# A change to a kernel

A Trainium2 kernel in Tile for eight cores. Each change is traced through the code before it is run; then its result is given, and at the end why.

## The inputs

From the reference program:

~~~python
D_MODEL = 1024
BATCH = 1
SEQ = 256
DEPTH = 2
GRID_W = 64
CTX_LEN = 256
N_GROUPS = 4
GROUP_W = D_MODEL // 4
MIX_W = 4 * GROUP_W
SUB_W = GROUP_W // N_GROUPS
CHUNK = 128
POOL_WINDOWS = (2, 4, 8, 16)
MLA_HEADS = 4
QK_NOPE = 64
QK_ROPE = 32
V_HEAD = 64
QK_HEAD = QK_NOPE + QK_ROPE
Q_LORA = 3 * D_MODEL // 16
KV_LORA = D_MODEL // 8
ROPE_BASE = 10000.0
Q_BLOCK = 128
D_FF = 7 * D_MODEL // 2
N_EXPERTS = 8
TOP_K = 2
N_ADA = 6
EPS = 1e-6
N_DENSE = (DEPTH + 1) // 2
N_MOE = DEPTH // 2
OFF_A = 0
OFF_B = OFF_A + 2 * GROUP_W
OFF_CQ = OFF_B + GROUP_W
OFF_CKV = OFF_CQ + Q_LORA
OFF_CKR = OFF_CKV + KV_LORA
OFF_D = OFF_CKR + QK_ROPE
IN_W = OFF_D + GROUP_W
kernel_name = 'hybrid_parallel_groups_dit_block'
_drawn_inputs = setup_float32
def setup_float32(seed: int = 0) -> dict:
    key = jax.random.key(0)
    ks = iter(jax.random.split(key, 40))
    def nrm(shape, scale):
        return jax.random.normal(next(ks), shape, jnp.float32) * scale
    def gain(shape, noise=0.02):
        return 1.0 + nrm(shape, noise)
    D = D_MODEL
    return {
        'x': nrm((BATCH, SEQ, D), 1.0),
        'c': nrm((BATCH, D), 1.0),
        'ctx': nrm((BATCH, CTX_LEN, D), 1.0),
        'c_ctx': nrm((D,), 1.0),
        'ada_w': nrm((DEPTH, D, N_ADA * D), 0.5 * D ** -0.5),
        'ada_b': nrm((DEPTH, N_ADA * D), 0.02),
        'norm1_g': gain((DEPTH, D)),
        'w_in': nrm((DEPTH, D, IN_W), D ** -0.5),
        'gmlp_norm_g': gain((DEPTH, GROUP_W)),
        'spatial_w': nrm((DEPTH, N_GROUPS, CHUNK, CHUNK), CHUNK ** -0.5),
        'spatial_b': gain((DEPTH, N_GROUPS, CHUNK)),
        'pool_w': nrm((DEPTH, N_GROUPS, SUB_W, SUB_W), SUB_W ** -0.5),
        'pool_scale': gain((DEPTH, GROUP_W), 0.1),
        'q_norm_g': gain((DEPTH, Q_LORA)),
        'w_uq': nrm((DEPTH, Q_LORA, MLA_HEADS * QK_HEAD), Q_LORA ** -0.5),
        'kv_norm_g': gain((DEPTH, KV_LORA)),
        'w_ukv': nrm((DEPTH, KV_LORA, MLA_HEADS * (QK_NOPE + V_HEAD)), KV_LORA ** -0.5),
        'qk_q_g': gain((DEPTH, QK_HEAD)),
        'qk_k_g': gain((DEPTH, QK_HEAD)),
        'fourier_w': nrm((DEPTH, GROUP_W, GROUP_W), GROUP_W ** -0.5),
        'w_out': nrm((DEPTH, MIX_W, D), MIX_W ** -0.5),
        'norm2_g': gain((DEPTH, D)),
        'ffn_w_gate': nrm((N_DENSE, D, D_FF), D ** -0.5),
        'ffn_w_up': nrm((N_DENSE, D, D_FF), D ** -0.5),
        'ffn_w_down': nrm((N_DENSE, D_FF, D), D_FF ** -0.5),
        'router_w': nrm((N_MOE, D, N_EXPERTS), D ** -0.5),
        'moe_w_gate': nrm((N_MOE, N_EXPERTS, D, D_FF), D ** -0.5),
        'moe_w_up': nrm((N_MOE, N_EXPERTS, D, D_FF), D ** -0.5),
        'moe_w_down': nrm((N_MOE, N_EXPERTS, D_FF, D), D_FF ** -0.5),
    }
def setup_float32(seed=0):
    import zlib
    import numpy as np
    out = dict(_drawn_inputs(seed))
    spreads = {}
    factors = {'ctx': 5.045,
     'norm1_g': 4.306,
     'gmlp_norm_g': 8.0,
     'spatial_b': 8.0,
     'pool_scale': 2.672,
     'q_norm_g': 8.0,
     'kv_norm_g': 8.0,
     'qk_q_g': 8.0,
     'qk_k_g': 8.0,
     'norm2_g': 3.465}
    for name, (base, spread) in spreads.items():
        noise = np.random.default_rng([zlib.crc32(name.encode()), seed]).standard_normal(out[name].shape)
        drawn = base * np.exp(spread * noise) if base else spread * noise
        out[name] = jnp.asarray(drawn.astype(out[name].dtype))
    for name, factor in factors.items():
        out[name] = (out[name] * factor).astype(out[name].dtype)
    return out
def setup_inputs():
    return {k: jnp.asarray(v).astype(jnp.bfloat16) for k, v in setup_float32(0).items()}
~~~

## The kernel

This version passes the check below. Parts that the changes do not touch are left out, as marked.

~~~python
import numpy as np
import concourse.bass as bass
from concourse import mybir
from concourse.kernels.custom_comms.mesh import (
    tile_mesh_allgather_device,
    tile_mesh_alltoall_device,
    tile_mesh_reducescatter_device,
)
F32 = mybir.dt.float32
F16 = mybir.dt.float16
BF16 = mybir.dt.bfloat16
AF = mybir.ActivationFunctionType
ALU = mybir.AluOpType
AX = mybir.AxisListType
GROUPS = [list(range(8))]
EPS = 1e-6
D = 1024
KC = 8
# ... lines 19 to 42 left out
def host_tables():
    L = 256
# ... lines 45 to 48 left out
    for r in range(8):
        a, g = r // 4, r % 4
        w = (2, 4, 8, 16)[g]
        lo = np.clip(t - w // 2, 0, L)
        hi = np.clip(t - w // 2 + w, 0, L)
# ... lines 54 to 60 left out
    cc = np.stack([np.cos(angc) / 8.0, -np.sin(angc) / 8.0], 1)
# ... lines 62 to 65 left out
    S = np.concatenate([-np.sin(ra)[:, :, None], np.sin(ra)[:, :, None]], 2).reshape(L, 32)
# ... lines 67 to 92 left out
    pair = ((m_[:, None] // 64 == m_[None] // 64) & (m_[:, None] % 16 == m_[None] % 16)).astype(np.float16)
# ... lines 94 to 105 left out
    return dict(
        t1=t1.astype(np.float16), t2=t2.astype(np.float16),
        selp=selp, tri=tri.astype(np.float16), iota=iota.astype(np.float16),
        pair=pair,
        i16=np.eye(128, dtype=np.float16),
    )
def kernel(tc, ins, outs):
# ... lines 113 to 119 left out
    with contextlib.ExitStack() as es:
# ... lines 121 to 123 left out
        mx = mx_cm.__enter__()
# ... lines 125 to 127 left out
        def sm(shape, dt=F32, name="sm"):
            return ps.tile(shape, dt, tag="sm", name=name)
# ... lines 130 to 135 left out
        es.enter_context(tc.manual_schedule(engines={mybir.EngineType.SP, mybir.EngineType.Pool}))
# ... lines 137 to 140 left out
        i16 = cp.tile([128, 128], F16, name="i16")
# ... lines 142 to 149 left out
        for s, nm in enumerate(("x", "ctx")):
            src = ins[nm][0]
# ... lines 152 to 159 left out
        def load_wi(l):
            wi[l] = mx.tile([128, KC, NW], BF16, name=f"wi{l}", tag="wi")
            win = ins["w_in"][l].rearrange("(k p) n -> p k n", p=128)
            dma(out=wi[l][:, :, OCQ:OKR + 32], in_=win[:, :, OFF_CQ:OFF_D])
        def load_mixer(l):
            win = ins["w_in"][l].rearrange("(k p) n -> p k n", p=128)
            dma(out=wi[l][:, :, OV:OV + 256], in_=win[:, :, 256:512])
            dma(out=wi[l][:, :, OU:OU + 64], in_=win[:, :, bass.ds(grp * 64, 64)])
            uq[l] = mx.tile([128, 2, 128], BF16, name=f"uq{l}", tag="uq")
            dma(out=uq[l][:, 0, 0:96], in_=ins["w_uq"][l, 0:128, :])
            dma(out=uq[l][0:64, 1, 0:96], in_=ins["w_uq"][l, 128:192, :])
            ukv[l] = mx.tile([128, 128], BF16, name=f"ukv{l}", tag="ukv")
            dma(out=ukv[l][:], in_=ins["w_ukv"][l])
            dma(out=wi[l][:, :, OZ:OZ + 64], in_=win[:, :, bass.ds(grp * 64 + OFF_B, 64)])
            dma(out=wi[l][:, :, OZ + 64:OZ + 128], in_=win[:, :, bass.ds(grp * 64 + OFF_D, 64)])
# ... lines 175 to 207 left out
        def gate(ap):
            n = ngate[0]
            ngate[0] += 1
            dma(out=gsc[0:1, n * 4:n * 4 + 1] if ap.dtype == F16 else gsf[0:1, n:n + 1], in_=ap)
        mh = cp.tile([128, 16], F32, name="mh")
# ... lines 213 to 221 left out
        pt = sm([128, 16], F16, name="cT")
# ... lines 223 to 225 left out
        i16bf = cp.tile([128, 128], BF16, name="i16bf")
        nc.vector.tensor_copy(i16bf[:], i16[:])
        pt = sm([128, 44], BF16, name="nT")
# ... lines 229 to 246 left out
        def ada_send(l, sb2, during=None):
            adaR[l] = cp.tile([96, 128], F32, name=f"adaR{l}")
            with tc.collective(replica_groups=GROUPS, shared_outs=[adaR[l][:]], sems=1) as cc:
                cc.remote_dma_broadcast_einops(adaR[l][:], sb2[:], remote_sem=cc.sems[0], repeat="R p f -> S (R p) f")
                if during:
                    during()
                cc.wait_inc(cc.sems[0], 16, acquire=[adaR[l][:]])
        def ada_fin(l):
            adaH[l] = cp.tile([96, 128], F16, name=f"adaH{l}")
            nc.vector.tensor_copy(adaH[l][:], adaR[l][:])
            pt3 = sm([128, 96], name="ada_t3")
            nc.tensor.transpose(pt3[:], adaR[l][:], i32[0:96, 0:96])
            adaT[l] = cp.tile([128, 48, 2], F32, name=f"adaT{l}")
            nc.vector.tensor_copy(adaT[l][:].rearrange("p a b -> p (a b)"), pt3[:])
# ... lines 261 to 273 left out
        xo = []
        for s, nm in enumerate(("x", "ctx")):
            xo.append(mx.tile([128, 256], BF16, name=f"xo{s}"))
# ... lines 277 to 281 left out
        pair = mx.tile([128, 128], F32, name="pair")
# ... lines 283 to 306 left out
        pre = pre_cm.__enter__()
# ... lines 308 to 310 left out
        def mod_vectors(l):
            for w, (sh, sc) in enumerate(((0, 1), (3, 4))):
                for s in range(2):
                    A = cp.tile([128, KC], F32, name=f"A{l}{w}{s}")
                    nc.vector.scalar_tensor_tensor(out=A[:], in0=adaT[l][:, sc * 8:sc * 8 + 8, s], scalar=1.0, in1=ng[:, w, l, :], op0=ALU.add, op1=ALU.mult)
                    modA[l, w, s] = (A, adaT[l][:, sh * 8:sh * 8 + 8, s])
# ... lines 317 to 324 left out
        def gate_bcast(l, i):
            for s in range(2 if l == 0 else 1):
                gb[l, i, s] = mx.tile([128, D], F16, name=f"gb{l}{i}{s}", tag=f"gb{s}")
                bcast_rows(l, (2, 5)[i], s, 128, gb[l, i, s][:])
# ... lines 329 to 353 left out
        for k in range(KC):
# ... lines 355 to 357 left out
            for s in range(2):
                A, B = modA[0, 0, s]
# ... lines 360 to 384 left out
        def prep_tr(l):
            pt = sm([128, 128], BF16, name="wspT")
            nc.tensor.transpose(pt[:], wsp[l][:], i16bf[:])
            wspT = mx.tile([128, 128], BF16, name=f"wspT{l}")
            nc.vector.tensor_copy(wspT[:], pt[:])
            pt = sm([128, 2, 64], BF16, name="fwT")
            for c in range(2):
                nc.tensor.transpose(pt[:, c, :], fw[l][:, c * 128:(c + 1) * 128], i16bf[0:64, 0:64])
            fwT = mx.tile([128, 2, 64], BF16, name=f"fwT{l}")
            nc.vector.tensor_copy(fwT[:], pt[:])
            prep[l] = prep[l] + (wspT, fwT)
        def prep_out(l):
            wspT, fwT = prep[l][3:5]
            w1 = w1t[l]
            pt = bigp()
            for h in range(2):
                for c in range(2):
                    nc.tensor.matmul(pt[h][64:128, :], fwT[:, c, :], wod[l][:, c, h * 512:(h + 1) * 512], start=(c == 0), stop=(c == 1))
            nc.scalar.copy(w1[64:128, 0:512], pt[0][64:128, :])
            nc.scalar.copy(w1[64:128, 512:1024], pt[1][64:128, :])
            prep[l] = prep[l] + (w1,)
# ... lines 406 to 411 left out
        def mixer_body(l, hT, S, part):
# ... lines 413 to 415 left out
            T = S * 128
            V_, A_, G_, M_ = nc.vector, nc.scalar, nc.gpsimd, nc.tensor
# ... lines 418 to 438 left out
            pss = sm([128, 16], name="pss")
            for i in range(4):
                M_.matmul(pss[:, i:i + 1], sqkv[:, i * 128:(i + 1) * 128], oneb[:], start=True, stop=True)
            if l == 0:
                prep_tr(0)
            w8 = wk.tile([128, 2, 4], F32, name="w8")
            V_.tensor_scalar(out=w8[:], in0=pss[:, 0:4].unsqueeze(1).broadcast_to([128, 2, 4]), scalar1=1.0 / 128, scalar2=EPS, op0=ALU.mult, op1=ALU.add)
            r8 = wk.tile([128, 2, 4], F32, name="r8")
            G_.tensor_tensor(out=r8[:].rearrange("p a b -> p (a b)"), in0=w8[:].rearrange("p a b -> p (a b)"), in1=mhp[:], op=ALU.pow)
            sqk = wk.tile([96, 512], BF16, name="sqk")
            A_.activation(sqk[:], pX[0:96, :], AF.Square)
            kg = wk.tile([128, 512], F16, name="kg")
            V_.tensor_tensor(out=kg[:], in0=pX[:], in1=kCS[:], op=ALU.mult)
            pcq = sm([128, 2, T], name="pcq")
            kmm(v3(pcq[:, 0, :]), (OCQ, OCQ + 128), h_own)
            kmm(v3(pcq[0:64, 1, :]), (OCQ + 128, OCQ + 192), h_own)
            for i in range(4):
                M_.matmul(pss[:, 4 + 2 * i:6 + 2 * i], sqk[:, i * 128:(i + 1) * 128], sel2, start=True, stop=True)
            cqT = wk.tile([128, 2, 256], F16, name="cqT")
            A_.activation(cqT[:, 0, 0:T], pcq[:, 0, :], AF.Copy, scale=gc[:, 1:2])
            A_.activation(cqT[0:64, 1, 0:T], pcq[0:64, 1, :], AF.Copy, scale=gc[0:64, 2:3])
            sqc = wk.tile([128, 2, 256], BF16, name="sqc")
            A_.activation(sqc[:, 0, 0:T], pcq[:, 0, :], AF.Square)
            A_.activation(sqc[0:64, 1, 0:T], pcq[0:64, 1, :], AF.Square)
            ssk = pss[:, 4:12].rearrange("p (i j) -> p i j", j=2)
            y4 = wk.tile([128, 4], F32, name="y4")
            V_.scalar_tensor_tensor(out=y4[:], in0=ssk[:, :, 1], scalar=96 * EPS, in1=w8[:, 0, :], op0=ALU.add, op1=ALU.mult)
            V_.tensor_tensor(out=y4[:], in0=y4[:], in1=ssk[:, :, 0], op=ALU.add)
            a4 = wk.tile([128, 4], F32, name="a4")
            G_.tensor_tensor(out=a4[:], in0=y4[:], in1=mhp[:, 0:4], op=ALU.pow)
            pu = sm([64, T], name="pu_")
            kmm(v3(pu[:]), (OU, OU + 64), h_own)
            pq = sm([128, T], name="pq")
            M_.matmul(pq[:], uq[l][:, 0, :], cqT[:, 0, 0:T], start=True, stop=False)
            M_.matmul(pq[:], uq[l][0:64, 1, :], cqT[0:64, 1, 0:T], start=False, stop=True)
            sqq = wk.tile([96, 256], BF16, name="sqq")
            A_.activation(sqq[:, 0:T], pq[0:96, :], AF.Square)
            qg = wk.tile([128, 256], F16, name="qg")
            V_.tensor_tensor(out=qg[:, 0:T], in0=pq[:], in1=qCS[:, 0:T], op=ALU.mult)
            ab = wk.tile([128, 2, 4], F16, name="ab")
            V_.tensor_copy(ab[:, 0, :], a4[:])
            V_.tensor_tensor(out=ab[:, 1, :], in0=a4[:], in1=r8[:, 1, :], op=ALU.mult)
            pBC = sm([128, 4, 128], name="pBC")
            for i in range(4):
                M_.matmul(pBC[0:64, i, :], ab[:, 0, i:i + 1].broadcast_to([128, 64]), i16[:], start=True, stop=True)
                M_.matmul(pBC[64:128, i, :], ab[:, 1, i:i + 1].broadcast_to([128, 64]), i16[:], start=True, stop=True)
            pqa = sm([128, T], name="pqa")
            M_.matmul(pqa[:], dup, qg[:, 0:T], start=True, stop=True)
            qa = wk.tile([128, 256], F16, name="qa")
            A_.copy(qa[:, 0:T], pqa[:])
            kT = wk.tile([128, 512], F16, name="kT")
            V_.tensor_tensor(out=kT[:], in0=kg[:], in1=pBC[:].rearrange("p a b -> p (a b)"), op=ALU.mult)
            for s in own:
                M_.matmul(pss[:, 12 + s:13 + s], sqc[:, 0, s * 128:(s + 1) * 128], oneb[:], start=True, stop=False)
                M_.matmul(pss[:, 12 + s:13 + s], sqc[0:64, 1, s * 128:(s + 1) * 128], oneb[0:64], start=False, stop=True)
                M_.matmul(pss[:, 14 + s:15 + s], sqq[:, s * 128:(s + 1) * 128], oneb[0:96], start=True, stop=True)
            y6 = wk.tile([128, 2, 2], F32, name="y6")
            V_.tensor_scalar(out=y6[:, 1, 0:S], in0=pss[:, 12:12 + S], scalar1=EPS / 192, scalar2=EPS * EPS, op0=ALU.mult, op1=ALU.add)
            V_.scalar_tensor_tensor(out=y6[:, 0, 0:S], in0=pss[:, 14:14 + S], scalar=1.0 / 96, in1=y6[:, 1, 0:S], op0=ALU.mult, op1=ALU.add)
            rq = wk.tile([128, 2, 2], F32, name="rq")
            G_.tensor_tensor(out=rq[:, 0, 0:S], in0=y6[:, 0, 0:S], in1=mhp[:, 0:S], op=ALU.pow)
            uT = wk.tile([64, 256], F32, name="uT")
            A_.activation(uT[:, 0:T], pu[:], AF.Gelu_apprx_tanh)
# ... lines 502 to 507 left out
            for s in own:
                pS = sm([128, 512], name="pS")
                nk, off = (512, 0) if s == 0 else (256, 256)
                M_.matmul(pS[:, 0:nk], qa[:, s * 128:(s + 1) * 128], kT[:, off:512], start=True, stop=True)
                V_.reduce_max(mxv[:, s:s + 1], pS[:, 0:nk], axis=AX.X)
                V_.tensor_scalar(out=nb_[:, s:s + 1], in0=mxv[:, s:s + 1], scalar1=rq[:, 0, s:s + 1], scalar2=-1.0, op0=ALU.mult, op1=ALU.mult)
                A_.activation(P[:, s * 512:s * 512 + nk], pS[:, 0:nk], AF.Exp, bias=nb_[:, s:s + 1], scale=rq[:, 0, s:s + 1], accum_out=ls[:, s:s + 1])
            uv = wk.tile([128, 2, 256], F32, name="uv")
            ssv = wk.tile([128, 2], F32, name="ssv")
            jk = wk.tile([128, 256], BF16, name="jk")
            pvs = []
            for s in own:
                pv = sm([128, 256], name="pv")
                for k in range(KC):
                    M_.matmul(pv[:], hT[:, k, bass.ds(half * 128 + s * 256, 128)], W[:, k, OV:OV + 256], start=(k == 0), stop=(k == KC - 1))
                pvs.append(pv)
            pV = sm([128, 4, 64], name="pV")
            for i in range(4):
                M_.matmul(pV[:, i, :], kvT[:, i * 128:(i + 1) * 128], ukv[l][:, 64:128], start=True, stop=True)
            V = wk.tile([128, 4, 64], F16, name="V")
            V_.tensor_tensor(out=V[:], in0=pV[:], in1=r8[:, 0, :].unsqueeze(2).broadcast_to([128, 4, 64]), op=ALU.mult)
            V_.reciprocal(rl[:, 0:S], ls[:, 0:S])
            dgs = []
            for s in own:
                dg = wk.tile([128, 128], F16, name="dg", bufs=2)
                V_.tensor_scalar(out=dg[:], in0=i16[:], scalar1=rl[:, s:s + 1], scalar2=None, op0=ALU.mult)
                dgs.append(dg)
            pz = sm([128, 4, 128], name="pz")
            nz = 2 * S
            for i in range(nz):
                for k in range(KC):
                    M_.matmul(pz[:, i, :], hT[:, k, i * 128:(i + 1) * 128], W[:, k, OZ:OZ + 128], start=(k == 0), stop=(k == KC - 1))
            for s in own:
                A_.activation(uv[:, s, :], pvs[s][:], AF.Gelu_apprx_tanh)
                A_.activation(jk[:], uv[:, s, :], AF.Square, accum_out=ssv[:, s:s + 1])
            zt = wk.tile([128, 4, 128], F16, name="zt")
            A_.copy(zt[:, 0:nz], pz[:, 0:nz])
# ... lines 545 to 547 left out
            for s in own:
                n = 4 if s == 0 else 2
                pT = sm([128, 4, 128], name="pT")
                for j in range(n):
                    M_.matmul(pT[:, j, :], P[:, s * 512 + j * 128:s * 512 + (j + 1) * 128], dgs[s][:], start=True, stop=True)
                PT = wk.tile([128, 4, 128], F16, name="PT", bufs=2)
                V_.tensor_copy(PT[:, 0:n], pT[:, 0:n])
                PTs.append(PT)
            if l == 0:
                prep_out(0)
            wspT, w1 = prep[l][3], prep[l][5]
            yv = wk.tile([128, 2], F32, name="yv")
            V_.tensor_scalar(out=yv[:, 0:S], in0=ssv[:, 0:S], scalar1=1.0 / 256, scalar2=EPS, op0=ALU.mult, op1=ALU.add)
            G_.tensor_tensor(out=rq[:, 1, 0:S], in0=yv[:, 0:S], in1=mhp[:, 0:S], op=ALU.pow)
            dfs = []
            for s in own:
                pb_ = sm([128, 384], name="pbcs")
                for c in range(2):
                    M_.matmul(pb_[:], zt[:, 2 * s + c, :], bcs[:, c, :], start=(c == 0), stop=(c == 1))
                df = wk.tile([128, 384], F16, name="df", bufs=2)
                A_.copy(df[:], pb_[:])
                dfs.append(df)
            for s in own:
                ch = [0, 1, 2, 3] if s == 0 else [2, 3]
                pO = sm([128, 128], name="pO")
                for j, c in enumerate(ch):
                    M_.matmul(pO[64:128, :], V[:, c, :], PTs[s][:, j, :], start=(j == 0), stop=(j == len(ch) - 1))
                V_.tensor_copy(yT0[64:128, s, :], pO[64:128, :])
            vn = wk.tile([128, 2, 64], F16, name="vn")
            for s in own:
                V_.tensor_scalar(out=vn[:, s, :], in0=uv[:, s, bass.ds(grp * 64, 64)], scalar1=rq[:, 1, s:s + 1], scalar2=None, op0=ALU.mult)
            pm = sm([64, 2, 128], name="pmix")
            for s in own:
                M_.matmul(pm[:, s, :], vn[:, s, :], wspT[:], start=True, stop=True)
            p2s = []
            for s in own:
                p2 = sm([128, 128], name="yb")
                M_.matmul(p2[0:64, :], wpl[l][:], dfs[s][0:64, 0:128], start=True, stop=True)
                M_.matmul(p2[64:128, :], ccm[64:128, 0, :], dfs[s][64:128, 128:256], start=True, stop=False)
                M_.matmul(p2[64:128, :], ccm[64:128, 1, :], dfs[s][64:128, 256:384], start=False, stop=True)
                A_.activation(yT1[:, s, :], p2[:], AF.Copy, scale=gc[:, 5:6])
            mt = wk.tile([64, 2, 128], F32, name="mt")
            for s in own:
                V_.scalar_tensor_tensor(out=mt[:, s, :], in0=pm[:, s, :], scalar=gc[0:64, 6:7], in1=bsp[l][:], op0=ALU.mult, op1=ALU.add)
                V_.tensor_tensor(out=yT0[0:64, s, :], in0=mt[:, s, :], in1=uT[:, s * 128:(s + 1) * 128], op=ALU.mult)
            for s in own:
                G_.memset(part[s][:], 0.0)
            for s in own:
                pv = part[s][:].rearrange("p f n -> p (f n)")
                pt = bigp()
                for h in range(2):
                    hs = slice(h * 512, (h + 1) * 512)
                    M_.matmul(pt[h][:], yT1[:, s, :], w1[:, hs], start=True, stop=False)
                    M_.matmul(pt[h][:], yT0[:, s, :], wo0[l][:, hs], start=False, stop=True)
                    V_.tensor_tensor(out=pv[:, bass.ds(half * 1024 + h * 512, 512)], in0=pt[h][:], in1=gb[l, 0, s][:, h * 512:(h + 1) * 512], op=ALU.mult)
            table(AF.Silu)
            if l == 0:
                for i in (2, 0, 1, 3):
                    G_.memset(dns[i][0:64, 3, :], 0.0)
        def rs_own(part, T, name):
            r = cp.tile([T, D], F16, name=name, tag="rso")
            tile_mesh_reducescatter_device(tc, r[:], part[:], "R (S p) f n -> S (f p) n", sizes={"S": 8}, replica_groups=GROUPS)
            return r
        def resid(r, xo_, T, xn_):
            ss = wk.tile([64, 2], F32, name="nss")
            rs = wk.tile([64, 2], F32, name="nrs")
            junk = wk.tile([64, D], F16, name="njunk", tag="junk")
            for h in range(2):
                hs = slice(h * 512, (h + 1) * 512)
                nc.vector.tensor_tensor(out=xn_[0:T, hs], in0=r[0:T, hs], in1=xo_[:, hs], op=ALU.add)
                nc.scalar.activation(junk[0:T, hs], xn_[0:T, hs], AF.Square, accum_out=ss[0:T, h:h + 1])
            nc.vector.tensor_scalar(out=rs[0:T, 0:1], in0=ss[0:T, 0:1], scalar1=ss[0:T, 1:2], scalar2=EPS * D, op0=ALU.add, op1=ALU.add)
# ... lines 620 to 663 stand in the diff
        def to_feature(ag, T, l, w, o):
            for s in range(2):
                A, B = modA[l, w, s]
                for k in range(KC):
                    pt = sm([128, 256], F16, name="agT")
                    for f in range(2):
                        nc.tensor.transpose(pt[:, f * 128:(f + 1) * 128], ag[:, 2 * s + f, k * 128:(k + 1) * 128], i16[:])
                    modulate((k + s) % 2, o[:, k, s * 256:(s + 1) * 256], pt[:], A[:, k:k + 1], B[:, k:k + 1])
        def gate_up(gu, h, fT):
            sg = wk.tile([128, 4, 512], F16, name="sg")
            for i in range(4):
                pg = sm([128, 512], name="pg")
                for k in range(KC):
                    nc.tensor.matmul(pg[:], gu[:, k, i * 128:(i + 1) * 128], h[:, k, :], start=(k == 0), stop=(k == KC - 1))
                lo = (i - 1) % 4
                nc.scalar.activation(sg[64:128, lo, :], pg[0:64, :], AF.Silu)
                if i < 3:
                    nc.scalar.activation(sg[0:64, i, :], pg[64:128, :], AF.Silu)
                else:
                    nc.vector.tensor_tensor(out=fT[64:128, 3, :], in0=sg[64:128, 3, :], in1=pg[64:128, :], op=ALU.mult)
            for i in range(3):
                pu = sm([128, 512], name="pu")
                for k in range(KC):
                    nc.tensor.matmul(pu[:], gu[:, k, 512 + i * 128:512 + (i + 1) * 128], h[:, k, :], start=(k == 0), stop=(k == KC - 1))
                nc.vector.tensor_tensor(out=fT[:, i, :], in0=sg[:, i, :], in1=pu[:], op=ALU.mult)
        pre_cm.__exit__(None, None, None)
        part0 = [mx.tile([128, 2, D], F16, name=f"part0{s}", tag=f"part{s}") for s in range(2)]
        gate_bcast(0, 0)
        mix_cm = tc.sbuf_pool(name="mix0", bufs=1, reuse_waits="tile")
        wk = mix_cm.__enter__()
# ... lines 694 to 705 stand in the diff
        moe_w[1] = load_moe(1)
        ffn_cm = tc.sbuf_pool(name="ffn", bufs=1, reuse_waits="tile")
        wk = ffn_cm.__enter__()
        h2T = mx.tile([128, KC, 512], F16, name="h2T", tag="hT")
        to_feature(ag0, 64, 0, 1, h2T)
        fT = wk.tile([128, 4, 512], F16, name="fT")
        nc.gpsimd.memset(fT[0:64, 3, :], 0.0)
# ... lines 713 to 719 stand in the diff
                for h in range(2):
                    for c in range(4):
# ... lines 722 to 734 stand in the diff
        x1r = mx.tile([32, D], F32, name="x1r", tag="rcv0")
        for a in range(2):
            for h in range(4):
                dma(out=x1r[a * 16:(a + 1) * 16, h * 256:(h + 1) * 256], in_=xr[0][a * 64 + h * 16:a * 64 + h * 16 + 16, :])
        moe_w[2] = load_moe(2)
        moe_w[3] = load_moe(3)
        ng2 = mx.tile([32, D], BF16, name="ng2", tag="xo")
        dma(out=ng2[:], in_=ins["norm2_g"][1:2, :].broadcast_to([32, D]))
        rwt = cp.tile([128, KC, 8], BF16, name="rwt")
        dma(out=rwt[:], in_=ins["router_w"][0].rearrange("(k p) e -> p k e", p=128))
        selp = cp.tile([96, 128], F32, name="selp")
        dma(out=selp[:], in_=tabs["selp"][bass.ds(pid, 1)].rearrange("o p q -> (o p) q"))
        tri = cp.tile([128, 128], F16, name="tri")
        dma(out=tri[:], in_=tabs["tri"][:, :])
        iota = cp.tile([128, 513], F16, name="iota")
        dma(out=iota[:], in_=tabs["iota"][:, :])
        h3T = mx.tile([128, KC, 512], F16, name="h3T", tag="hT")
        to_feature(ag1, 64, 1, 0, h3T)
        part1 = mx.tile([128, 2, D], F16, name="part1", tag="part0")
        mix_cm = tc.sbuf_pool(name="mix1", bufs=1, reuse_waits="tile")
# ... lines 755 to 759 left out
        Abc = mx.tile([32, D], F16, name="Abc", tag="gb0")
        Bbc = mx.tile([32, D], F16, name="Bbc", tag="gb1")
        bcast_rows(1, 4, 0, 32, Abc[:])
        nc.vector.scalar_tensor_tensor(out=Abc[:], in0=Abc[:], scalar=1.0, in1=ng2[:], op0=ALU.add, op1=ALU.mult)
        bcast_rows(1, 3, 0, 32, Bbc[:])
        x3 = cp.tile([32, D], F32, name="x3")
        rs_ = resid(r2, x1r[:], 32, x3)
        hn = cp.tile([32, D], F16, name="hn")
        nc.vector.tensor_scalar(out=hn[:, 0:640], in0=x3[:, 0:640], scalar1=rs_, scalar2=None, op0=ALU.mult)
        nc.scalar.activation(hn[:, 640:1024], x3[:, 640:1024], AF.Copy, scale=rs_)
        hms = cp.tile([32, D], F16, name="hms")
        nc.vector.tensor_tensor(out=hms[:], in0=hn[:], in1=Abc[:], op=ALU.mult)
        pt = sm([128, KC, 32], F16, name="hoT")
        for k in range(KC):
            nc.tensor.transpose(pt[:, k, :], hn[:, k * 128:(k + 1) * 128], i16[0:32, 0:32])
        hoT = cp.tile([128, KC, 32], F16, name="hoT")
        A2, B2 = modA[1, 1, 0]
        nc.vector.tensor_tensor(out=hoT[:], in0=pt[:], in1=A2[:].unsqueeze(2).broadcast_to([128, KC, 32]), op=ALU.mult)
        nc.vector.tensor_tensor(out=hoT[:], in0=hoT[:], in1=B2.unsqueeze(2).broadcast_to([128, KC, 32]), op=ALU.add)
        nc.vector.tensor_tensor(out=hms[:], in0=hms[:], in1=Bbc[:], op=ALU.add)
        mx_cm.__exit__(None, None, None)
        mo = es.enter_context(tc.sbuf_pool(name="mo", bufs=1, reuse_waits="tile"))
        for i in (4, 5):
            gus.append(mo.tile([128, KC, 896], BF16, name=f"gu{i}"))
            dns.append(mo.tile([128, 4, D], BF16, name=f"dn{i}"))
        gate(r2[0:1, 0:1])
        load_moe(4, 1)
        hm = mo.tile([128, 2, D], F16, name="hm")
        rt = mo.tile([128, 2, 26], F16, name="rt")
        x3c = mo.tile([128, 2, 128], F32, name="x3c")
        pl = sm([32, 8], name="lg")
        for k in range(KC):
            nc.tensor.matmul(pl[:], hoT[:, k, :], rwt[:, k, :], start=(k == 0), stop=(k == KC - 1))
        lg = mo.tile([32, 8], F32, name="lg")
        m8 = mo.tile([32, 8], F32, name="m8")
        ro = mo.tile([32, 26], F16, name="ro")
        mk = mo.tile([32, 8], F32, name="mk")
        dd = mo.tile([32, 1], F32, name="dd")
        onesf = mo.tile([128, 8], F32, name="onesf")
        cs = mo.tile([32, 8], F32, name="cs")
        nc.vector.memset(onesf[:], 1.0)
        with tc.collective(replica_groups=GROUPS, shared_outs=[hm[:], rt[:], x3c[:]], sems=3) as cc:
            inc_h = cc.remote_dma_broadcast_einops(hm[:], hms[:], remote_sem=cc.sems[0], repeat="R (f q) n -> S (R q) f n", sizes={"q": 16})
            nc.vector.tensor_copy(lg[:], pl[:])
            nc.vector.max(m8[:], lg[:])
            nc.vector.tensor_scalar(out=mk[:], in0=lg[:], scalar1=m8[:, 1:2], scalar2=None, op0=ALU.is_ge)
            nc.vector.tensor_scalar(out=ro[:, 0:8], in0=lg[:], scalar1=m8[:, 0:1], scalar2=None, op0=ALU.is_ge)
            nc.vector.tensor_tensor(out=dd[:], in0=m8[:, 1:2], in1=m8[:, 0:1], op=ALU.subtract)
            nc.vector.tensor_tensor_scan(cs[:], onesf[0:32, 0:8], mk[:], 0.0, ALU.mult, ALU.add)
            nc.vector.tensor_tensor(out=ro[:, 8:16], in0=mk[:], in1=ro[:, 0:8], op=ALU.subtract)
            nc.vector.tensor_copy(ro[:, 24:25], dd[:])
            nc.vector.tensor_tensor(out=ro[:, 16:24], in0=cs[:], in1=mk[:], op=ALU.subtract)
            nc.vector.tensor_tensor(out=ro[:, 25:26], in0=dd[:], in1=ro[:, 24:25], op=ALU.subtract)
            inc_r = cc.remote_dma_broadcast_einops(rt[:], ro[:], remote_sem=cc.sems[1], repeat="R (f q) n -> S (R q) f n", sizes={"q": 16})
            inc_x = cc.remote_dma_broadcast_einops(x3c[:], x3[:], remote_sem=cc.sems[2], rearrange="R (f q) (S d) -> S (R q) f d", sizes={"q": 16})
            cc.wait_inc(cc.sems[1], inc_r, acquire=[rt[:]])
            cc.wait_inc(cc.sems[0], inc_h, acquire=[hm[:]])
            cc.wait_inc(cc.sems[2], inc_x, acquire=[x3c[:]])
        P = mo.tile([128, 8, 2, 256], BF16, name="Pe", tag="Pe")
        us = mo.tile([128, 3, 256], F16, name="us")
        nc.gpsimd.memset(us[:], 0.0)
        nc.scalar.activation(P[:, :, 0, 128:256], iota[:, 0:128].unsqueeze(1).broadcast_to([128, 8, 128]), AF.Copy, scale=0.0)
        fes = [mo.tile([128, 4, 256], BF16, name=f"fe{i}") for i in range(2)]
        sgs = [mo.tile([128, 4, 256], F16, name=f"sg{i}") for i in range(2)]
        for i in range(2):
            nc.vector.memset(fes[i][0:64, 3, :], 0.0)
            nc.scalar.activation(sgs[i][:], iota[:, 0:256].unsqueeze(1).broadcast_to([128, 4, 256]), AF.Copy, scale=0.0)
        nc.gpsimd.memset(dns[4][0:64, 3, :], 0.0)
        nc.gpsimd.memset(dns[5][0:64, 3, :], 0.0)
        gate(rt[0:1, 0, 0:1])
        moe_w[4] = load_moe(4, 2)
        moe_w[5] = load_moe(5)
        pt = sm([128, 128], name="g2p")
        nc.tensor.matmul(pt[:], selp[:], adaR[1][:], start=True, stop=True)
        g2c = mo.tile([128, 128], F32, name="g2c")
        nc.scalar.copy(g2c[:], pt[:])
        mm = mo.tile([128, 2, 8], F16, name="mm")
        nc.vector.tensor_tensor(out=mm[:], in0=rt[:, :, 0:8], in1=rt[:, :, 8:16], op=ALU.add)
        pp = sm([128, 6, 8], name="pos")
        T_, O_ = tri, ones
        def acc(dst, terms):
            for n, (a_, b_) in enumerate(terms):
                nc.tensor.matmul(dst, a_[:], b_, start=(n == 0), stop=(n == len(terms) - 1))
        lt = [rt[:, a, 16:24] for a in range(2)]
        acc(pp[:, 4, :], [(O_, mm[:, 0]), (O_, mm[:, 1])])
        acc(pp[:, 5, :], [(O_, lt[0]), (O_, lt[1])])
        acc(pp[:, 0, :], [(T_, mm[:, 0])])
        acc(pp[:, 1, :], [(O_, mm[:, 0]), (T_, mm[:, 1])])
        acc(pp[:, 2, :], [(T_, mm[:, 0]), (O_, lt[0]), (O_, lt[1])])
        acc(pp[:, 3, :], [(O_, mm[:, 0]), (T_, mm[:, 1]), (O_, lt[0]), (O_, lt[1])])
        pps = mo.tile([128, 6, 8], F32, name="pps")
        nc.vector.tensor_copy(pps[:], pp[:])
        pp = pps
        ci = mo.tile([1, 16], mybir.dt.int32, name="ci")
        nc.vector.tensor_scalar(out=ci[:, 0:8], in0=pp[0:1, 4, :], scalar1=8.0, scalar2=None, op0=ALU.max)
        nc.vector.tensor_copy(ci[:, 8:16], pp[0:1, 5, :])
        lm = mo.tile([128, 2, 8], F32, name="lm")
        nc.vector.scalar_tensor_tensor(out=lm[:], in0=pp[:, 0:2, :], scalar=1.0, in1=mm[:], op0=ALU.add, op1=ALU.mult)
# ... lines 858 to 863 left out
        pm_cm = tc.psum_pool(name="pm", bufs=1, reuse_waits="tile")
        pm_ = pm_cm.__enter__()
        banks = [pm_.tile([128, 4, 256], F32, name=f"pmb{i}") for i in range(4)]
        pk = mo.tile([128, 8, 768], F16, name="pk", tag="pk")
        why = "each count is clamped to at least 8 and at most every one of the 256 tokens picks an expert once; offsets sum to at most 512"
        def regs(eng, lo, n, mn, mx_):
            return nc.values_load_multi_w_load_instructions(ci[0:1, lo:lo + n], engines=[eng], min_val=mn, max_val=mx_, skip_runtime_bounds_check_because=why)[1]
# ... lines 871 to 888 left out
        def R(e):
# ... lines 890 to 893 left out
        def gatherX(e):
            shapes(e)
            XT = mo.tile([128, KC, 256], BF16, name="XT", tag="XT", bufs=3)
            for h in range(2):
                px = R(max(e - 1, 0))[2 + h]
                for k4 in range(4):
                    k = h * 4 + k4
                    for a in range(2):
                        nc.tensor.matmul(px[:, k4, :].shape_from_register(pe_s[e]), hm[:, a, k * 128:(k + 1) * 128], P[:, e, a, :].shape_from_register(pe_s[e]), start=(a == 0), stop=(a == 1))
                xo_ = XT[:, h * 4:h * 4 + 4, :]
# ... lines 904 to 907 left out
            return XT
        def gateup(e, XT):
            gu = moe_w[e][0]
            sr = pe_s[e]
            pg, pu = R(e)[0:2]
            fe, sg = fes[e % 2], sgs[e % 2]
            for i in range(4):
                for k in range(KC):
                    nc.tensor.matmul(pg[:, i, :].shape_from_register(sr), gu[:, k, i * 128:(i + 1) * 128], XT[:, k, :].shape_from_register(sr), start=(k == 0), stop=(k == KC - 1))
# ... lines 917 to 920 left out
            for i in range(3):
                for k in range(KC):
                    nc.tensor.matmul(pu[:, i, :].shape_from_register(sr), gu[:, k, 512 + i * 128:640 + i * 128], XT[:, k, :].shape_from_register(sr), start=(k == 0), stop=(k == KC - 1))
            nc.scalar.activation(us[:].shape_from_register(ac_s[e][0]), pu[:, 0:3, :].shape_from_register(ac_s[e][0]), AF.Copy)
            nc.vector.tensor_tensor(out=fe[:, 0:3, :], in0=sg[:, 0:3, :], in1=us[:], op=ALU.mult)
        def down(e):
            dn, fe, sr = moe_w[e][1], fes[e % 2], pe_s[e]
            for h in range(2):
                py = R(min(e + 1, 7))[2 * h]
# ... lines 930 to 933 left out
                if h == 0:
                    nc.scalar.copy(pk[:, 0:4, bass.ds(offA[e], 256)], py[:])
                else:
                    nc.vector.tensor_copy(pk[:, 4:8, bass.ds(offD[e], 256)], py[:])
        def zero(i):
            nc.scalar.activation(banks[i][:], iota[:, 0:256].unsqueeze(1).broadcast_to([128, 4, 256]), AF.Copy, scale=0.0)
        zero(0)
        zero(1)
        XT = {0: gatherX(0)}
# ... lines 943 to 946 left out
        gateup(0, XT[0])
        XT[1] = gatherX(1)
        sp = mo.tile([128, 2, 2, 8], F32, name="sp")
        s12 = mo.tile([128, 2, 2], F32, name="s12")
        gg = mo.tile([128, 2, 2], F32, name="gg")
        gd = mo.tile([128, 2, 2], F32, name="gd")
        eul = mo.tile([128, 4], F32, name="eul")
        nc.gpsimd.memset(eul[:, 0:2], float(np.e))
        nc.gpsimd.memset(eul[:, 2:4], -1.0)
        nc.gpsimd.tensor_tensor(out=gd[:, :, 0], in0=rt[:, :, 24], in1=rt[:, :, 25], op=ALU.add)
        nc.gpsimd.tensor_tensor(out=gd[:, :, 0], in0=eul[:, 0:2], in1=gd[:, :, 0], op=ALU.pow)
        nc.gpsimd.tensor_scalar(out=gd[:, :, 1], in0=gd[:, :, 0], scalar1=1.0, scalar2=None, op0=ALU.add)
        nc.gpsimd.tensor_tensor(out=gg[:, :, 0], in0=gd[:, :, 1], in1=eul[:, 2:4], op=ALU.pow)
        nc.gpsimd.tensor_tensor(out=gg[:, :, 1], in0=gd[:, :, 0], in1=gg[:, :, 0], op=ALU.mult)
        for w in range(2):
            nc.vector.tensor_tensor(out=sp[:, :, w, :], in0=pp[:, 2:4, :], in1=rt[:, :, w * 8:w * 8 + 8], op=ALU.mult)
        nc.vector.tensor_reduce(out=s12[:], in_=sp[:], axis=AX.X, op=ALU.add)
        PG = mo.tile([128, 2, 512], F16, name="PG")
        PG2 = mo.tile([128, 512], F16, name="PG2")
        for a in range(2):
            nc.gpsimd.tensor_scalar(out=PG[:, a, :], in0=iota[:, 0:512], scalar1=s12[:, a, 0:1], scalar2=gg[:, a, 0:1], op0=ALU.is_equal, op1=ALU.mult)
            nc.gpsimd.tensor_scalar(out=PG2[:], in0=iota[:, 0:512], scalar1=s12[:, a, 1:2], scalar2=gg[:, a, 1:2], op0=ALU.is_equal, op1=ALU.mult)
            nc.gpsimd.tensor_tensor(out=PG[:, a, :], in0=PG[:, a, :], in1=PG2[:], op=ALU.add)
        for e in range(8):
            if e < 7:
                gateup(e + 1, XT[e + 1])
            if e < 6:
                XT[e + 2] = gatherX(e + 2)
            down(e)
# ... lines 976 to 1011 stand in the diff
~~~

## The check

Each version is built for the chip and then run in the instruction-level simulator with its race detector on. The run must end, and the outputs must be finite and agree with the reference within bounds. A version can fail by a data race, a semaphore race, a deadlock, NaN or inf, wrong values, a read of memory that it has not written, or a refusal by the build. The simulator fills memory that was never written with NaN and refuses most reads of bytes that still belong to an earlier tile. Tile gives a tile its slot at its first write; tiles of one tag take their slots in the order in which the code first writes them, while other ready work may be reordered; a deadlock over slots is found when the kernel is built.

## Change 1, to the kernel above

~~~diff
--- before.py
+++ after.py
@@ -620,44 +620,82 @@
             nc.vector.tensor_scalar(out=rs[0:T, 0:1], in0=rs[0:T, 0:1], scalar1=1.0 / D, scalar2=None, op0=ALU.mult)
             nc.gpsimd.tensor_tensor(out=rs[0:T, 1:2], in0=rs[0:T, 0:1], in1=mh[0:T, 0:1], op=ALU.pow)
             return rs[0:T, 1:2]
-        def reduce_norm(s, rcv, xs, xd):
-            pr = sm([128, 256], name="pr")
-            for q in range(5):
-                nc.tensor.matmul(pr[:], i16[:], rcv[:, q, :], start=(q == 0), stop=(q == 4))
-            t = mx.tile([128, 256], F32, name="rsum", tag=f"rsum{s}")
-            nc.vector.tensor_tensor(out=t[:], in0=rcv[:, 5, :], in1=rcv[:, 6, :], op=ALU.add)
-            nc.vector.tensor_tensor(out=t[:], in0=t[:], in1=rcv[:, 7, :], op=ALU.add)
-            nc.vector.tensor_tensor(out=t[:], in0=t[:], in1=xs[:], op=ALU.add)
-            nc.vector.tensor_tensor(out=xd[:], in0=pr[:], in1=t[:], op=ALU.add)
-            st = mx.tile([128, 4], F32, name="rst", tag=f"rst{s}")
-            jk = mx.tile([128, 256], F16, name="rjk", tag=f"rjk{s}")
-            nc.scalar.activation(jk[:], xd[:], AF.Square, accum_out=st[:, 0:1])
-            pq = sm([128, 1], name="pq_")
-            nc.tensor.matmul(pq[:], pair[:], st[:, 0:1], start=True, stop=True)
-            nc.vector.tensor_scalar(out=st[:, 1:2], in0=pq[:], scalar1=1.0 / D, scalar2=EPS, op0=ALU.mult, op1=ALU.add)
-            nc.gpsimd.tensor_tensor(out=st[:, 2:3], in0=st[:, 1:2], in1=mh[:, 0:1], op=ALU.pow)
-            xn_ = mx.tile([128, 256], F16, name="rxn", tag=f"rxn{s}")
-            nc.vector.tensor_scalar(out=xn_[:], in0=xd[:], scalar1=st[:, 2:3], scalar2=None, op0=ALU.mult)
-            return xn_
-        def exchange(l, parts, xs, xd, make, between):
+        def exchange(l, parts, base, xd, make, late=None):
             rcv = [mx.tile([128, 8, 256], F16, name=f"rcv{l}{s}", tag=f"rcv{s}") for s in range(2)]
             ag = mx.tile([128, 4, D], F16, name=f"ag{l}", tag="ag")
             ags = [ag[:, 2 * s:2 * s + 2, :] for s in range(2)]
-            with tc.collective(replica_groups=GROUPS, shared_outs=[rcv[0][:], rcv[1][:], ag[:]], sems=4) as cc:
+            pr, st, tt, xn_ = {}, {}, {}, {}
+            V_, A_, G_, M_ = nc.vector, nc.scalar, nc.gpsimd, nc.tensor
+            ident = i16bf if l == 0 else i16
+            def pre(s):
+                pr[s] = sm([128, 256], name="pr")
+                st[s] = mx.tile([128, 4], F32, name="rst", tag=f"rst{s}")
+                tt[s] = mx.tile([128, 256], F16, name="rsum", tag=f"rsum{s}")
+                for n, b in enumerate(base[s]):
+                    M_.matmul(pr[s][:], ident[:], b[:], start=(n == 0), stop=False)
+            def tsum(s):
+                V_.tensor_tensor(out=tt[s][:], in0=rcv[s][:, 5, :], in1=rcv[s][:, 6, :], op=ALU.add)
+                V_.tensor_tensor(out=tt[s][:], in0=tt[s][:], in1=rcv[s][:, 7, :], op=ALU.add)
+            def acc(s, lo, hi):
+                for q in range(lo, hi):
+                    M_.matmul(pr[s][:], i16[:], rcv[s][:, q, :], start=False, stop=False)
+                if hi == 5:
+                    M_.matmul(pr[s][:], i16[:], tt[s][:], start=False, stop=True)
+            def sq(s):
+                jk = mx.tile([128, 256], F16, name="rjk", tag=f"rjk{s}")
+                A_.activation(jk[:], pr[s][:], AF.Square, accum_out=st[s][:, 0:1])
+            def stat(s):
+                pq = sm([128, 1], name="pq_")
+                M_.matmul(pq[:], pair[:], st[s][:, 0:1], start=True, stop=True)
+                V_.tensor_scalar(out=st[s][:, 1:2], in0=pq[:], scalar1=1.0 / D, scalar2=EPS, op0=ALU.mult, op1=ALU.add)
+                G_.tensor_tensor(out=st[s][:, 2:3], in0=st[s][:, 1:2], in1=mh[:, 0:1], op=ALU.pow)
+            def scale(s):
+                xn_[s] = mx.tile([128, 256], F16, name="rxn", tag=f"rxn{s}")
+                V_.tensor_scalar(out=xn_[s][:], in0=pr[s][:], scalar1=st[s][:, 2:3], scalar2=None, op0=ALU.mult)
+            with tc.manual_schedule(), tc.collective(replica_groups=GROUPS, shared_outs=[rcv[0][:], rcv[1][:], ag[:]], sems=4) as cc:
                 def a2a(s):
                     make(s)
                     return cc.remote_dma_broadcast_einops(rcv[s][:], parts[s][:], remote_sem=cc.sems[s], rearrange="R (S p) f (h n) -> S (f h p) R n", sizes={"p": 16, "h": 4})
-                def gat(s, xn_):
-                    return cc.remote_dma_broadcast_einops(ags[s], xn_[:], remote_sem=cc.sems[2 + s], repeat="R (f h q) n -> S (R q) f (h n)", sizes={"q": 16, "h": 4})
-                incs = [a2a(s) for s in range(2)]
-                between()
+                def gat(s):
+                    scale(s)
+                    return cc.remote_dma_broadcast_einops(ags[s], xn_[s][:], remote_sem=cc.sems[2 + s], repeat="R (f h q) n -> S (R q) f (h n)", sizes={"q": 16, "h": 4})
+                incs = [a2a(0)]
+                if l == 0:
+                    pre(0)
+                    pre(1)
+                incs.append(a2a(1))
                 cc.wait_inc(cc.sems[0], incs[0], acquire=[rcv[0][:]])
                 if l == 0:
                     cc.wait_inc(cc.sems[1], incs[1], acquire=[rcv[1][:]])
-                inc_a = [gat(0, reduce_norm(0, rcv[0], xs[0], xd[0]))]
-                if l == 1:
+                    gate(rcv[0][0:1, 0, 0:1])
+                    load_wi(1)
+                else:
+                    pre(0)
+                    pre(1)
+                tsum(0)
+                acc(0, 0, 5)
+                sq(0)
+                if l == 0:
+                    acc(1, 0, 3)
+                    tsum(1)
+                    stat(0)
+                    acc(1, 3, 5)
+                    sq(1)
+                    inc_a = [gat(0)]
+                    stat(1)
+                    inc_a.append(gat(1))
+                else:
+                    late()
+                    stat(0)
+                    inc_a = [gat(0)]
                     cc.wait_inc(cc.sems[1], incs[1], acquire=[rcv[1][:]])
-                inc_a.append(gat(1, reduce_norm(1, rcv[1], xs[1], xd[1])))
+                    tsum(1)
+                    acc(1, 0, 5)
+                    sq(1)
+                    stat(1)
+                    inc_a.append(gat(1))
+                for s in range(2 if l == 0 else 1):
+                    V_.tensor_copy(xd[s][:], pr[s][:])
                 for s in range(2):
                     cc.wait_inc(cc.sems[2 + s], inc_a[s], acquire=[ags[s]])
             return ag
@@ -694,12 +732,11 @@
         mixer(0, hT, 2, part0)
         mix_cm.__exit__(None, None, None)
         wk = mx
-        load_wi(1)
-        load_mixer(1)
         xr = [mx.tile([128, 256], F32, name=f"xr{s}") for s in range(2)]
-        ag0 = exchange(0, part0, xo, xr, lambda s: None, lambda: None)
+        ag0 = exchange(0, part0, [[xo[0]], [xo[1]]], xr, lambda s: None)
         ada_send(1, ada(1))
         gate(ag0[0:1, 3, 0:1])
+        load_mixer(1)
         load_gains(1)
         load_out(1)
         moe_w[0] = load_moe(0)
@@ -713,7 +750,14 @@
         gate_up(ffw[0], h2T, fT)
         gate_bcast(0, 1)
         partf = [mx.tile([128, 2, D], F16, name=f"partf{s}", tag=f"part{s}") for s in range(2)]
+        xhl = [[mx.tile([128, 256], F16, name=f"x{n}{s}") for n in "hl"] for s in range(2)]
+        for s in range(2):
+            nc.vector.tensor_copy(xhl[s][0][:], xr[s][:])
+            nc.vector.tensor_tensor(out=xhl[s][1][:], in0=xr[s][:], in1=xhl[s][0][:], op=ALU.subtract)
+        ada_fin(1)
+        mod_vectors(1)
         prep[1] = prep_weights(1)
+        prep_tr(1)
         def ffn_down(s):
             for f in range(2 * s, 2 * s + 2):
                 pt = bigp()
@@ -722,13 +766,8 @@
                         nc.tensor.matmul(pt[h][:], fT[:, c, f * 128:(f + 1) * 128], ffw[1][:, c, h * 512:(h + 1) * 512], start=(c == 0), stop=(c == 3))
                 for h in range(2):
                     nc.vector.tensor_tensor(out=partf[s][:, f % 2, h * 512:(h + 1) * 512], in0=pt[h][:], in1=gb[0, 1, s][:, h * 512:(h + 1) * 512], op=ALU.mult)
-        def between1():
-            ada_fin(1)
-            mod_vectors(1)
-            gate_bcast(1, 0)
-            prep_tr(1)
-            prep_out(1)
-        ag1 = exchange(1, partf, xr, xr, ffn_down, between1)
+        ag1 = exchange(1, partf, xhl, xr, ffn_down, lambda: gate_bcast(1, 0))
+        prep_out(1)
         ffn_cm.__exit__(None, None, None)
         wk = mx
         gate(ag1[0:1, 3, 0:1])
@@ -976,36 +1015,41 @@
             if e < 2:
                 moe_w[e + 6] = load_moe(e + 6)
         pm_cm.__exit__(None, None, None)
-        pm_ = es.enter_context(tc.psum_pool(name="pe", bufs=2, reuse_waits="tile"))
+        pm_ = es.enter_context(tc.psum_pool(name="pe", bufs=1, reuse_waits="tile"))
         PGT = mo.tile([128, 4, 256], F16, name="PGT")
+        yD = mo.tile([128, 8, 512], F16, name="yD", tag="Pe")
+        ysum = [mo.tile([128, 2, 256], F16, name=f"ysum{h}") for h in range(2)]
+        ysl = [mo.tile([128, 2, 128], F16, name=f"ysl{h}") for h in range(2)]
+        fo = mo.tile([128, 2, 128], BF16, name="fo")
+        fin = mo.tile([128, 8, 256], BF16, name="fin", tag="pk")
+        fin2 = mo.tile([128, 2, D], BF16, name="fin2", tag="XT", bufs=3)
         for c in range(4):
-            pt = pm_.tile([128, 256], F16, tag="A", name="pgt")
+            pt = pm_.tile([128, 256], F16, tag="A", name="pgt", bufs=2)
             for a in range(2):
                 nc.tensor.transpose(pt[:, a * 128:(a + 1) * 128], PG[:, a, c * 128:(c + 1) * 128], i16[:])
             nc.scalar.copy(PGT[:, c, :], pt[:])
-        yD = mo.tile([128, 8, 512], F16, name="yD", tag="Pe")
-        pt = pm_.tile([128, 4, 128], F32, tag="A", name="ytp")
-        ysl = mo.tile([128, 4, 128], F16, name="ysl")
-        with tc.collective(replica_groups=GROUPS, shared_outs=[yD[:]], sems=2) as cc:
+        with tc.manual_schedule(), tc.collective(replica_groups=GROUPS, shared_outs=[yD[:], fin[:]], sems=3) as cc:
             incs = [cc.remote_dma_broadcast_einops(yD[:, :, h * 256:(h + 1) * 256], pk[:, :, h * 256:(h + 1) * 256], remote_sem=cc.sems[h], rearrange="R p S c -> S p R c") for h in range(2)]
             for h in range(2):
                 cc.wait_inc(cc.sems[h], incs[h], acquire=[yD[:, :, h * 256:(h + 1) * 256]])
-        for c in range(4):
-            for q in range(8):
-                nc.tensor.matmul(pt[:, c, :], yD[:, q, c * 128:(c + 1) * 128], i16[:], start=(q == 0), stop=(q == 7))
-            if c % 2:
-                nc.vector.tensor_copy(ysl[:, c - 1:c + 1, :], pt[:, c - 1:c + 1, :])
-        pf = pm_.tile([128, 2, 128], F32, tag="A", name="pf")
-        for a in range(2):
-            for c in range(4):
-                nc.tensor.matmul(pf[:, a, :], PGT[:, c, a * 128:(a + 1) * 128], ysl[:, c, :], start=(c == 0), stop=(c == 3))
-        ft = mo.tile([128, 2, 128], F32, name="ft")
-        nc.vector.tensor_tensor(out=ft[:], in0=pf[:], in1=g2c[:].unsqueeze(1).broadcast_to([128, 2, 128]), op=ALU.mult)
-        fo = mo.tile([128, 256], BF16, name="fo")
-        nc.vector.tensor_tensor(out=fo[:].rearrange("p (a n) -> p a n", a=2), in0=ft[:], in1=x3c[:], op=ALU.add)
-        fin = mo.tile([128, 8, 256], BF16, name="fin", tag="pk")
-        tile_mesh_allgather_device(tc, fin[:], fo[:], "R p f -> S p R f", replica_groups=GROUPS)
-        fin2 = mo.tile([128, 2, D], BF16, name="fin2", tag="XT", bufs=3)
+            pf = [pm_.tile([128, 128], F32, name=f"pf{a}") for a in range(2)]
+            for h in range(2):
+                hs = slice(h * 256, (h + 1) * 256)
+                pt = pm_.tile([128, 2, 128], F32, name=f"ytp{h}")
+                nc.vector.tensor_tensor(out=ysum[h][:], in0=yD[:, 4:6, hs], in1=yD[:, 6:8, hs], op=ALU.add)
+                for c in range(2):
+                    for q in range(6):
+                        src = yD[:, q, h * 256 + c * 128:h * 256 + (c + 1) * 128] if q < 4 else ysum[h][:, q - 4, c * 128:(c + 1) * 128]
+                        nc.tensor.matmul(pt[:, c, :], src, i16[:], start=(q == 0), stop=(q == 5))
+                nc.vector.tensor_tensor(out=ysl[h][:], in0=pt[:], in1=g2c[:].unsqueeze(1).broadcast_to([128, 2, 128]), op=ALU.mult)
+            for h in range(2):
+                for a in range(2):
+                    for c in range(2):
+                        nc.tensor.matmul(pf[a][:], PGT[:, 2 * h + c, a * 128:(a + 1) * 128], ysl[h][:, c, :], start=(h == 0 and c == 0), stop=(h == 1 and c == 1))
+            for a in range(2):
+                nc.vector.tensor_tensor(out=fo[:, a, :], in0=pf[a][:], in1=x3c[:, a, :], op=ALU.add)
+            inc = cc.remote_dma_broadcast_einops(fin[:], fo[:].rearrange("p a n -> p (a n)"), remote_sem=cc.sems[2], repeat="R p f -> S p R f")
+            cc.wait_inc(cc.sems[2], inc, acquire=[fin[:]])
         for a in range(2):
             nc.vector.tensor_copy(fin2[:, a, :].rearrange("p (r d) -> p r d", r=8), fin[:, :, a * 128:(a + 1) * 128])
             dma(out=out[0, a * 128:(a + 1) * 128, :], in_=fin2[:, a, :])
~~~

### Trace

1. The diff in order.
 - `reduce_norm` goes. `exchange` becomes steps `pre`, `tsum`, `acc`, `sq`, `stat`, `scale` under `tc.manual_schedule()`, touching `pr` (tag `sm`), `rst`, `rsum` (now F16), `rjk`, `rxn`, `rcv0/1`, `ag` and four semaphores.
 - `load_wi(1)` moves into exchange 0 behind a new `gate`; `load_mixer(1)` moves after `gate(ag0...)`.
 - `xhl` adds four F16 tiles of [128,256]. `ada_fin(1)`, `mod_vectors(1)` and `prep_tr(1)` move ahead of exchange 1; `gate_bcast(1, 0)` becomes `late`; `prep_out(1)` follows the exchange.
 - The tail: PSUM pool `pe` gets bufs=1 with per-tile buffers. `yD` (tag `Pe`), `fin` (tag `pk`) and `fin2` (tag `XT`) are declared early. One manual collective now carries both the `pk` exchange and the `fin` broadcast, with three semaphores and `shared_outs=[yD[:], fin[:]]`.

2. Does the long accumulation in `pr[s]` stay one group? For l=0, `base[s]` holds one tile, so n=0 gives start=True. `acc(0,0,5)` adds q=0..4 with start=False, and `tt` closes with stop=True. For s=1, `acc(1,0,3)` adds q=0,1,2, and `acc(1,3,5)` adds q=3,4 and then `tt`, because hi==5. Planes 5, 6 and 7 enter through `tsum`. Each of the eight planes appears once and the base once. Both `pr` tiles are open together, but PSUM tiles are padded to a bank, so the start of `pr[1]` clears bits in another bank. The Trainium skill's PSUM page gives the zero region as the one bank times the quadrants written. The sum is complete.

3. Are the operands of those matmuls legal? l=0 uses `i16bf` with BF16 `xo`; l=1 uses F16 `i16` with F16 `xhl`. `rcv` and `tt` are F16. The square and the scaling read one PSUM input each. The hi/lo split writes `xhl[s][0]` and then `xhl[s][1] = xr - hi` before `pre` reads them, and `xr` is written by the copy that ends exchange 0. For l=1 the loop `range(2 if l == 0 else 1)` writes only `xr[0]`, and `x1r` reads only `xr[0]`. Rounding planes 5–7 to F16 costs little. Nothing fails here.

4. Does the fixed order of exchange 0 block itself? `tsum(1)` comes after both waits. `stat(0)` precedes `scale(0)` inside `gat(0)`; `stat(1)` precedes `gat(1)`. `gate(rcv[0]...)` stands after the acquire of `rcv[0]`. `load_wi(1)` takes tag `wi`, whose old readers are mixer 0. The width of `gsc` for one more gate is on left-out lines, so it stays open.

5. Exchange 1: `ffn_down(0)` and `ffn_down(1)` run through the two a2a calls, then `pre`, `tsum(0)`, `acc`, `sq(0)`, `late()`, `stat(0)`, `gat(0)`. `late` reads `adaH[1]`, written by the earlier `ada_fin(1)`. It takes slot `gb0`, whose prior contents `gb[0,1,0]` were last read in `ffn_down(0)`, already issued. The `sm` buffer count is left out, but the mixer keeps `pss`, `pu`, `pq` and others live together, so two `pr` plus two more is not larger than the printed use. No cycle shows.

6. Prep indices: `prep[1]` is three entries, then `wspT, fwT`, then `w1`. `prep_out(1)` after the exchange reads [3:5] and mixer 1 reads [3] and [5]. `prep_tr(1)` follows `prep_weights(1)`. The order holds.

7. PSUM at the tail: `pmb0..3` are 4*256*4 = 4096 bytes, two banks each, so `pm` took all eight banks. After it closes, tag `A` takes 2, `pf0/1` take 2 and `ytp0/1` take 2: six. In `ytp`, group c=0 ends at q=5 before c=1 starts in the same bank, and data survive the clearing of bits. `pf[0]` and `pf[1]` interleave across banks: start at h=0,c=0, stop at h=1,c=1. Clean.

8. Tail arithmetic: q=0..3 come from `yD`, and q=4,5 from `ysum`, which hold planes 4+6 and 5+7. All eight experts are covered. `ysl` is multiplied by `g2c`, which varies along d, so scaling before the `PGT` product is equivalent. `fo` gets `pf + x3c`. Values are right.

9. Which bytes does `fin` own? `pk` was made with tag="pk" and no bufs, in a pool of bufs=1, 8*768*2 = 12288 bytes per partition. `fin` has the same tag, so it needs that one slot, and gets it only after the last reader of `pk`. That reader is `cc.remote_dma_broadcast_einops(yD..., pk[...])` for h=0 and 1, inside the collective.

10. When must `fin` be ready? The collective opens with `shared_outs=[yD[:], fin[:]]`, telling peers that these buffers may be written; peers wait for that ready signal before a remote write. For `fin` it cannot be true before its slot is free, hence before this core's two `pk` sends finish reading. Those sends belong to the same collective and need the peers' readiness, which covers `fin` on their side too. The chain is: ready of `fin` needs release of `pk`; release of `pk` needs the sends; the sends need ready.

11. Does some line break that ring? Before the change, `fin` was the output of a separate `tile_mesh_allgather_device`, after the first collective had finished with `pk`. Now both live under one `with`. In every other printed collective (`rcv`/`ag`, `adaR`, `hm`/`rt`/`x3c`) the outs' previous tiles were last read before entry, so none shows a ready signal delayed per output. Manual scheduling also fixes the order with the entry ahead of the sends. `yD` on `Pe` is harmless: its old tile `P` was last read in `gatherX`.

12. Weighing: the exchanges close by their acquires and step order. The fault that remains is the slot of `fin`, held by `pk`, which is sent inside the collective that declares `fin` shared. If readiness is claimed at entry, the wait can never be met on any schedule and slot allocation would find it at build. The doubt is whether the builder delays the claim of a shared out to its first send, which no printed line shows. The forecast is a deadlock over the `pk` slot.

Verdict before the run: it deadlocks (chance of passing: 30 in 100).

### Result

The version deadlocked.

~~~text
concourse.bass_interp.DeadlockException: Deadlock detected!
Tile fin_2868 (needed by I-2888, InstRemoteDMABroadcastHostgenTriggerAnt from kernel.py::1031) is waiting for a slot of tag 'pk' of pool 'mo' (bufs=1); all of that tag's slots are held by pk_1762.
If the tiles on a line above must be live at the same time, raise bufs= for their tag or give some of them another tag.
Core 0, ins I-2889, InstRegisterAlu from kernel.py::1031 deadlocked waiting for instruction I-2888, InstRemoteDMABroadcastHostgenTriggerAnt from kernel.py::1031 to start in instruction I-2889
Core 0, ins I-2890, InstRemoteDMABroadcastHostgenTriggerAnt from kernel.py::1032 deadlocked waiting for instruction I-2888, InstRemoteDMABroadcastHostgenTriggerAnt from kernel.py::1031 to complete in instruction I-2890
Core 0, ins I-2890, InstRemoteDMABroadcastHostgenTriggerAnt from kernel.py::1032 deadlocked waiting for instruction I-2889, InstRegisterAlu from kernel.py::1031 to start in instruction I-2890
Core 0, ins I-2891, InstRemoteDMABroadcastHostgenTriggerAnt from kernel.py::1032 deadlocked waiting for instruction I-2890, InstRemoteDMABroadcastHostgenTriggerAnt from kernel.py::1032 to start in instruction I-2891
Core 0, ins I-2892, InstRemoteWaitInc from kernel.py::1034 deadlocked waiting for instruction I-2890, InstRemoteDMABroadcastHostgenTriggerAnt from kernel.py::1032 to complete in instruction I-2892
Core 0, ins I-2892, InstRemoteWaitInc from kernel.py::1034 deadlocked waiting for instruction I-2888, InstRemoteDMABroadcastHostgenTriggerAnt from kernel.py::1031 to complete in instruction I-2892
Core 0, ins I-2892, InstRemoteWaitInc from kernel.py::1034 deadlocked waiting for instruction I-2891, InstRemoteDMABroadcastHostgenTriggerAnt from kernel.py::1032 to start in instruction I-2892
Core 0, ins I-2893, InstRemoteWaitInc from concourse/kern
~~~

## Trying a fix

Steps 9, 10 and 12 found it: I-2888 at line 1031, the collective's entry, needs `fin_2868` in the `pk` slot of `pk_1762`; I-2890 at line 1032, which sends `pk`, waits for I-2888. `fin` needs a slot already free at entry; the three `XT` slots qualify.

~~~diff
--- before.py
+++ after.py
@@ -1022,5 +1022,5 @@
         ysl = [mo.tile([128, 2, 128], F16, name=f"ysl{h}") for h in range(2)]
         fo = mo.tile([128, 2, 128], BF16, name="fo")
-        fin = mo.tile([128, 8, 256], BF16, name="fin", tag="pk")
+        fin = mo.tile([128, 8, 256], BF16, name="fin", tag="XT", bufs=3)
         fin2 = mo.tile([128, 2, D], BF16, name="fin2", tag="XT", bufs=3)
         for c in range(4):
~~~

`fin` is 8*256*2 = 4096 bytes, the same as an `XT` tile and `fin2`, so no space is added. The last `XT` readers are the `gateup` matmuls, all before the collective, and `fin` and `fin2` take two of three slots. Entry then no longer waits for the sends of `pk`. The remaining risk is a race or a wrong value in the manually ordered exchanges that the deadlock hid. Chance of passing: 80 in 100.

The patched version passed the check.

The run confirms that the ring is gone and that nothing hidden behind it fails the check; the patched version was not run on a chip. The patch cures the fault. The `gateup` readers of `XT` already precede the sends of `pk` through `down`. It gives up nothing that the change set out to do: both exchanges stay in one collective. No other printed place needs mending.

## Why change 1 failed

Rule, from the message: the entry of a collective needs the slot of a tile in `shared_outs` before that collective's sends, so the old holder of that slot must have its last read before entry.

In the kernel before the change `fin` went to a separate `tile_mesh_allgather_device`, after the collective that sends `pk`, so the slot was free in time.

On a chip. The build stops while the instructions are being ordered, so no program exists and nothing reaches a chip.

The trace in hindsight. The forecast was right, and by the right cause. Steps 9 and 10 decided it. One remark in step 8 is false, though it does not touch the verdict: of the planes of `yD` it says "All eight experts are covered". In `rearrange="R p S c -> S p R c"` the index `R` is the sending core, and each core runs every expert in `for e in range(8)`. The eight planes are therefore the partial sums of the eight cores, and the experts lie along the columns. The sum over the planes is still complete.

The result settles the doubt in step 12, "whether the builder delays the claim of a shared out to its first send". It does not: the instruction that needs the slot comes from the `with` line, and the send waits for it to complete. It also confirms step 11, that no line breaks the ring.

Step 4 left the width of `gsc` open on left-out lines, and step 5 inferred the buffer count of `sm` from the mixer. The patched version keeps those parts of the change unaltered and passed the same check.

To carry over. When two exchanges are merged into one collective, check every tile in `shared_outs` for a slot whose old tile is still sent or read after the collective opens. If that send or read has to come after the opening, as the sends of `pk` do here, the opening needs the slot before what would release it, so another slot must be free by then; with `bufs=1` the tag has none.
